# A change to a kernel

A Trainium2 kernel in raw Bass. Each change is traced through the code before it is run; then its result is given, and at the end why.

## The inputs

From the reference program:

~~~python
D_MODEL = 1024
BATCH = 1
SEQ = 512
DEPTH = 1
HEAD_DIM = 64
ATTN_SCALE = HEAD_DIM ** -0.5
SWA_Q_HEADS = 8
SWA_KV_HEADS = 2
SWA_GROUP = SWA_Q_HEADS // SWA_KV_HEADS
SWA_WINDOW = 128
SWA_BLOCK = 128
MOBA_HEADS = 8
MOBA_BLOCK = 256
MOBA_TOPK = 3
MOBA_Q_CHUNK = 32
NUM_BUCKETS = 32
MAX_EXACT = NUM_BUCKETS // 2
MAX_DISTANCE = 2048
N_ATTN_HEADS = SWA_Q_HEADS + MOBA_HEADS
SWA_Q_W = SWA_Q_HEADS * HEAD_DIM
SWA_KV_W = SWA_KV_HEADS * HEAD_DIM
MOBA_W = MOBA_HEADS * HEAD_DIM
N_BRANCHES = 2
IN_WIDTHS = (SWA_Q_W, SWA_KV_W, SWA_KV_W, MOBA_W, MOBA_W, MOBA_W, D_MODEL, D_MODEL)
IN_TOTAL = SWA_Q_W + 2 * SWA_KV_W + 3 * MOBA_W + N_BRANCHES * D_MODEL
D_FF = 4 * D_MODEL
N_MOD = 6
RMS_EPS = 1e-6
DEPTH_2 = 2
CHUNK = 64
N_A = DEPTH_2 // 2
N_B = DEPTH_2 - N_A
CONV_WIDTH = 3
N_HEADS = 16
HEAD_DIM_2 = D_MODEL // N_HEADS
D_FF_2 = -(-8 * D_MODEL // (3 * 256)) * 256
Q_BLOCK = 128
LN_EPS = 1e-5
DEEPNORM_ALPHA = (2.0 * DEPTH_2) ** 0.25
def setup_inputs(seed=0):
    out = dict(first_inputs(seed))
    for name, value in second_inputs(seed + 1).items():
        if name != "x":
            out[name + "_2"] = value
    return out
def setup_inputs(seed=0):
    import zlib
    import numpy as np
    out = dict(_drawn_inputs(seed))
    spreads = {}
    factors = {'norm1_g': 8.0,
     'norm2_g': 3.367,
     'attn_sinks': 64.0,
     'final_g': 2.922,
     'b_ada_2': 4.093,
     'w_ada_kv_2': 2.913,
     'b_ada_kv_2': 8.0,
     'w_k_2': 5.517,
     'w_f_2': 8.0,
     'b_f_2': 8.0,
     'attn_w_q_2': 5.52}
    for name, (base, spread) in spreads.items():
        noise = np.random.default_rng([zlib.crc32(name.encode()), seed]).standard_normal(out[name].shape)
        drawn = base * np.exp(spread * noise) if base else spread * noise
        out[name] = __import__('jax').numpy.asarray(drawn.astype(out[name].dtype))
    for name, factor in factors.items():
        out[name] = (out[name] * factor).astype(out[name].dtype)
    return out
~~~

## The kernel

This version passes the check below. Parts that the changes do not touch are left out, as marked.

~~~python
import math
from contextlib import ExitStack
import numpy as np
import concourse.bass as bass
from concourse import mybir
F = mybir.dt.float32
R = mybir.dt.float32r
ALU = mybir.AluOpType
ACT = mybir.ActivationFunctionType
P = 128
T = 512
D = 1024
KT = D // P
# ... lines 14 to 19 left out
NW = 2
NRAW = 2
# ... lines 22 to 33 left out
SKEW = P * 648
# ... lines 35 to 55 left out
class Signal:
    def __init__(self, sem):
        self.sem, self.n, self.at = sem, 0, {}
    def up(self, *event, by=1):
        self.n += by
        return self.also(*event, by=by)
    def also(self, *event, by=1):
        assert self.at.setdefault(event, self.n) == self.n, event
        return by
# ... lines 65 to 67 left out
    def wait_ge(self, signal, *event):
        if self.counting:
            return
        value = signal.at[event]
        if value > self.met.get(signal.sem.name, 0):
            self.met[signal.sem.name] = value
            self.eng.wait_ge(signal.sem, value)
# ... lines 75 to 81 left out
SLOTS = []
# ... lines 83 to 86 left out
ROLE = {}
# ... lines 88 to 90 left out
def plan_ffn2(l):
    gate, up, down = (f"{w}{l}" for w in ("gate", "up", "down"))
# ... lines 93 to 99 left out
        for hf in range(2):
# ... lines 101 to 108 left out
    for hf in range(2):
# ... lines 110 to 148 left out
def mlp_bank(f, hf):
    return hf if f == 7 else (f + hf) % 2
# ... lines 151 to 171 left out
    kind, slot = job
# ... lines 173 to 271 left out
ADA_SUMS, ADA_LOADS, ADA_REST, ADA_BUF = {}, {}, {}, {}
def stream_ada():
    nxt = ADA_STREAM
    for name, first, hold, end, rate, nbuf in ADA_PARTS:
# ... lines 276 to 295 left out
def build(nc, a, out_t, scratch):
    with ExitStack() as ctx:
# ... lines 298 to 301 left out
        banks = ctx.enter_context(nc.psum_tensor("ps", [P, 8 * T], F))
        psum = [banks[:, T * i:T * (i + 1)] for i in range(8)]
        x_t = sb(ctx, [KT, T], F)
        raw = sb(ctx, [NRAW, 2048], F)
        WH = sb(ctx, [NW, 2048], R)
        WL = sb(ctx, [NW, 2048], R)
# ... lines 308 to 316 left out
        ada_mem, norm_mem = {}, {}
# ... lines 318 to 370 left out
        with ExitStack() as ph:
            Q2 = sb(ph, [16, T], R)
# ... lines 373 to 393 left out
        def ada_buffer(j):
            part, i = ADA_BUF[j]
# ... lines 396 to 404 left out
        col4 = cols[:, 56:64]
        X = [x_t[:, k, :] for k in range(KT)]
        HH = halves(H_t)
        hq = halves(KVt[:, 0:8192].rearrange("p (s k n) -> p s k n", s=2, k=KT))
# ... lines 409 to 414 stand in the diff
        bias_b = [xf[:, 2560:3072], xf[:, 3072:3584]]
        vt_b = X[7]
        AF = xf[:, 2560:3072]
        z1, z2, z3 = (xf[0:32, 512 * i:512 * (i + 1)] for i in range(3))
# ... lines 419 to 469 left out
        def mcol(v, k):
            return mods[:, v * 8 + k:v * 8 + k + 1]
        def slot_view(t, n):
            kt, w = SHAPE[SLOTS[n][0]]
            return t[:, n % NW, :].rearrange("p (kt n) -> p kt n", kt=kt)
        V0, V1 = 6, 12
        def head1(h):
            if h < 8:
                t, g = h // 2, h // 4
                kv = KV1[0]
                return dict(kind="swa", sink=small[:, h:h + 1], q=Qa[:, h, :], qt=("qa", t),
# ... lines 481 to 483 left out
                            r0=64 * (h % 2), s0=64 * g, table=h, width=256)
# ... lines 485 to 522 left out
        mm, = signals("matmul_group_done")
# ... lines 524 to 527 left out
        x_in = signals("x0_landed x1_landed xr0_landed xr1_landed")
# ... lines 529 to 538 left out
        a_evac, a_hi, a_norm, a_exp, a_gate = signals("act_evacuated act_hi_half act_norm_step act_probabilities act_forget")
        d_cols, d_ada, d_lo, d_evac, x_res, d_norm, d_soft, d_fox = signals(
            "dve_columns dve_ada_sum dve_lo_half dve_evacuated residual_added dve_norm_step dve_softmax_step dve_forget")
        p_lo, p_sum, p_ew, p_x, p_zero, p_fox = signals(
# ... lines 543 to 546 left out
        def ada_landed(j):
            part, i = ADA_BUF[j]
# ... lines 549 to 562 left out
        def program_pe(pe, on):
            slot, freed = [0], {}
# ... lines 565 to 569 left out
            def claim(b):
                for signal, event in freed.pop(b, ()):
                    on.wait_ge(signal, *event)
            def mm3(o, wh, wl, xh, xl, first, last):
                pe.matmul(o, wh, xh, start=first, stop=False)
                pe.matmul(o, wh, xl, start=False, stop=False)
                return pe.matmul(o, wl, xh, start=False, stop=last)
            def of_h(site):
                return lambda k: (HH[0][:, k, :], HH[1][:, k, :], [(lows_of(site), (site, k))])
            def highs_first(s, n, src, bset, name):
                hi, lo = slot_view(WH, n), slot_view(WL, n)
                for kt in range(4):
                    xh, xl, ready = src(kt)
                    on.wait_ge(a_hi, name, kt)
                    for i in range(4):
                        if kt == 0:
                            claim(4 * bset + i)
                        pe.matmul(psum[4 * bset + i][:, :], hi[:, kt, blocks[i]], xh, start=kt == 0, stop=False)
                    for i in range(4):
                        pe.matmul(psum[4 * bset + i][:, :], lo[:, kt, blocks[i]], xh, start=False, stop=False)
                    for signal, event in ready:
                        on.wait_ge(signal, *event)
                    for i in range(4):
                        ins = pe.matmul(psum[4 * bset + i][:, :], hi[:, kt, blocks[i]], xl, start=False, stop=False)
# ... lines 594 to 600 stand in the diff
                    if normed and not s:
                        highs_first(s, n, src, bset, normed)
# ... lines 603 to 622 stand in the diff
                            if i == 1 and mid:
                                mid()
                    else:
                        for kt in ks:
                            for i in range(4):
                                ins = tile(i, kt, kt == 0, final and kt == ks[3])
                                if final and kt == ks[3]:
                                    ins.then_inc(mm.sem, mm.up(*key, i))
                                    freed[4 * bset + i] = frees(i)
                            if kt == 2 and first:
                                first()
                        if not final:
                            ins.then_inc(mm.sem, mm.up("slot", n))
                        else:
                            mm.also("slot", n)
            def norm_shift(site, spare, signal, *event):
                claim(spare)
                on.wait_ge(signal, *event)
                pe.matmul(psum[spare][:, :], ones, X[0], start=True, stop=True).then_inc(mm.sem, mm.up(site, "shift"))
# ... lines 642 to 646 left out
            def norm_finish(site, layer, acc, rs_last):
                m = norm_mem[site]
                q, d, r = psum[3], psum[7], psum[5]
                idle = site != "n1"
                claim(3)
                if layer:
# ... lines 653 to 665 stand in the diff
                    pe.matmul(d[:, :], ones, m["dsum"], start=True, stop=True).then_inc(mm.sem, mm.up(site, "mean"))
                    freed[7] = [(d_norm, (site, "centred", 7))]
                else:
                    on.wait_ge(acc, "acc", site, 6 if idle else 7)
                    for i, c in enumerate(blocks):
                        ins = pe.matmul(q[:, i:i + 1], m["acc"][:, c], ones[:, 0:1], start=i == 0, stop=not idle,
# ... lines 672 to 679 stand in the diff
                    if idle:
                        idle_products(1)
                freed[3] = [(a_norm, (site, "root"))]
                claim(5)
                on.wait_ge(d_norm, site, "recip")
                for i, c in enumerate(blocks):
# ... lines 686 to 749 left out
            def job_unit(name, n, i, u, bank, site):
                hi, lo = slot_view(WH, n), slot_view(WL, n)
# ... lines 752 to 763 left out
                else:
                    on.wait_ge(lows_of(site), site, u)
                    ins = mm3(psum[bank][:, :], hi[:, u, blocks[i]], lo[:, u, blocks[i]], HH[0][:, u, :], HH[1][:, u, :],
                              u == 0, u == 7)
                if u == 7:
                    ins.then_inc(mm.sem, mm.up("job", n, i))
# ... lines 770 to 785 stand in the diff
                    ins.then_inc(mm.sem, mm.up("op", k))
                    if k % 2:
                        mm.also("slot", n)
                    freed[bank] = [(x_res, ("op", k))]
# ... lines 790 to 814 left out
            on.wait_ge(d_cols, "neg")
# ... lines 816 to 847 left out
            for hf in range(2):
                if hf:
                    gemm_a("w_in", 0, 2304 + 512, 2, of_h("h1"), 0, ("ga", 1), lambda i: [(a_evac, ("ga", 1, i))])
                gemm_a("w_branch_a", 0, 512 * hf, 1, of_a, 1, ("ya", hf), lambda i, hf=hf: [(d_evac, ("ya", hf, i))])
                gemm_a("w_in", 0, 3328 + 512 * hf, 2, of_h("h1"), 0, ("gb", hf), lambda i, hf=hf: [(a_evac, ("gb", hf, i))])
                gemm_a("w_branch_b", 0, 512 * hf, 1, of_b, 1, ("yb", hf), lambda i, hf=hf: [(d_evac, ("yb", hf, i))])
# ... lines 854 to 860 stand in the diff
                if what == "in":
                    gemm_a("w_mlp_in", 0, 512 * f, 2, of_h("h2"), f % 2, ("mi", f), lambda i, f=f: [(a_evac, ("mi", f, i))],
                           normed=None if f else "h2")
                    continue
# ... lines 865 to 871 stand in the diff
            at_end("pe", 3, mm)
            for hf in range(2):
                gemm_a("conv_w_in_2", 0, 1024 + 512 * hf, 2, of_h("h3"), hf, ("gc", hf), lambda i, hf=hf: [(a_evac, ("gc", hf, i))],
                       normed=None if hf else "h3", mid=(lambda: norm_shift("n4", 3, p_x, "n3", 0)) if hf else None)
                gemm_a("conv_w_in_2", 0, 2048 + 512 * hf, 2, of_h("h3"), 1 - hf, ("cv", hf), lambda i, hf=hf: [(d_evac, ("cv", hf, i))])
                gemm_a("conv_w_in_2", 0, 512 * hf, 2, of_h("h3"), hf, ("gb2", hf), lambda i, hf=hf: [(d_evac, ("gb2", hf, i))])
# ... lines 878 to 884 stand in the diff
                l = ROLE[n][0]
                take(*SLOTS[n])
                b = bank_set(n)
                hi, lo = slot_view(WH, n), slot_view(WL, n)
# ... lines 889 to 905 left out
                on.wait_ge(d_in, "lo", l, 3)
# ... lines 907 to 921 left out
            def ffn2(l, site, h):
                def hidden(f, k):
                    return hidden_of(l, f)[:, 0, k % 4, :], hidden_of(l, f)[:, 1, k % 4, :]
                def down4():
                    n = take("C", f"down{l}", 2560, 0)
                    slot_lo(on, n)
                    hi, lo = slot_view(WH, n), slot_view(WL, n)
                    for hf in range(2):
                        for kt in range(2):
                            on.wait_ge(d_lo, "act2", l, 4, kt)
                            for i in range(4):
# ... lines 933 to 937 left out
                                if kt == 1:
                                    ins.then_inc(mm.sem, mm.up("dn", l, 4, hf, i))
# ... lines 940 to 944 left out
                while slot[0] in ROLE and ROLE[slot[0]][0] == l:
                    n = slot[0]
                    what, f, part = ROLE[n][1:]
                    if in_products(n):
                        if (what, f, part) == ("gate", 5, 0):
                            norm_shift(site, 3, x_res, "dn", l, 3, 0)
                        seven_products(n)
                    elif what == "down4":
                        down4()
# ... lines 954 to 960 stand in the diff
            mm.also("end of h4")
            norm_finish("n5", True, d_norm, "times")
            at_end("pe", 5, mm)
            def forget():
                claim(0)
# ... lines 966 to 972 left out
            for hf in range(2):
                gemm_a("attn_w_q_2", 0, 512 * hf, 2, lambda k: (hq[0][:, k, :], hq[1][:, k, :], [(d_lo, ("hq", k))]), hf,
                       ("q2", hf), lambda i, hf=hf: [(d_lo, ("q2", 4 * hf + i))], first=forget if hf else None,
                       normed=None if hf else "hq")
# ... lines 977 to 1025 left out
        def places_of_values(name, bank, pair):
            vv = v_view(kv_of[name])
            src = psum[bank][:, :].rearrange("p (t n) -> p t n", t=2)
# ... lines 1029 to 1042 left out
        def turned_free(on, st, h, g):
            if h:
                last = {"causal": g, "swa": 2 * g + 1}[heads[st][h - 1]["kind"]]
# ... lines 1046 to 1065 left out
        def program_act(act, on):
            slot = [0]
            def convert(n):
# ... lines 1069 to 1071 left out
                act.activation(WH[:, n % NW, :], raw[:, n % NRAW, :], ACT.Copy).then_inc(w_hi.sem, w_hi.up("slot", n))
            def piece(n, c):
# ... lines 1074 to 1077 left out
                act.activation(WH[:, n % NW, s], raw[:, n % NRAW, s], ACT.Copy).then_inc(w_hi.sem, w_hi.up("slot", n, c))
            def take(count):
                for _ in range(count):
                    slot[0] += 1
                    if slot[0] < len(SLOTS) and slot[0] not in PIECED:
                        convert(slot[0])
            def square(site, k, signal, *event):
# ... lines 1085 to 1090 stand in the diff
                dst = m["sq"][(k - 1) % 2] if k else m["acc"]
                act.activation(dst, X[k], ACT.Square).then_inc(a_norm.sem, a_norm.up(site, "sq", k))
            def root(site, layer, eps):
                v, q = col4[:, 0:4], psum[3]
                if layer:
                    on.wait_ge(mm, site, "means")
                    act.activation(col4[:, 4:8], psum[1][:, 0:4], ACT.Square).then_inc(a_norm.sem, a_norm.up(site, "squared"))
                    on.wait_ge(d_norm, site, "var")
                    act.activation(v, v, ACT.Sqrt, bias=eps).then_inc(a_norm.sem, a_norm.up(site, "root"))
                else:
                    on.wait_ge(mm, site, "sums")
                    act.activation(v, q[:, 0:4], ACT.Sqrt, bias=eps).then_inc(a_norm.sem, a_norm.up(site, "root"))
            def shift(site, spare):
                on.wait_ge(mm, site, "shift")
                act.activation(norm_mem[site]["s"], psum[spare][:, :], ACT.Copy, scale=8.0).then_inc(
                    a_norm.sem, a_norm.up(site, "shift"))
            def modulate(site, name, k, src, A, B, fold, dst):
# ... lines 1108 to 1110 left out
                on.wait_ge(d_cols, *fold)
                on.wait_ge(d_norm, site, "times", k)
                if name in H_FREE:
                    on.wait_ge(mm, H_FREE[name])
                act.activation(dst[0][:, k, :], src, ACT.Identity, bias=B[:, k:k + 1], scale=A[:, k:k + 1]).then_inc(
# ... lines 1116 to 1118 left out
                act.activation(b, src, ACT.Identity, bias=B[:, k:k + 1], scale=A[:, k:k + 1]).then_inc(
                    a_norm.sem, a_norm.up(site, "mod", name, k))
# ... lines 1121 to 1123 left out
            def normed(site, name, A, B, fold, src=None):
# ... lines 1125 to 1139 left out
            def evacuate(name, n, i, bank):
# ... lines 1141 to 1145 left out
                    act.activation(sg_b[k], psum[bank][:, :], ACT.Copy).then_inc(a_evac.sem, a_evac.up("gate", k))
# ... lines 1147 to 1149 left out
                else:
                    kv_free(on, name)
                    on.wait_ge(mm, "job", n, i)
                    src, hi, lo = places_of_values(name, bank, i)
# ... lines 1154 to 1162 left out
            def attention(st, tiles_done, turns_done):
                tile, turn = tiles_done, turns_done
                for step in moved(stage_steps[st], ACT_MOVES[st]):
# ... lines 1166 to 1182 left out
                    elif what == "t":
                        h, g = step[1:]
                        src, hi, lo = weights_turned(st, h, g, 2 + turn % 2)
# ... lines 1186 to 1323 left out
            def ffn2(l, site):
# ... lines 1325 to 1347 left out
                for n in sorted(n for n in ROLE if ROLE[n][0] == l):
                    what, f, part = ROLE[n][1:]
# ... lines 1350 to 1385 left out
                                a_turn.sem, a_turn.up("hi", l, i))
# ... lines 1387 to 1460 left out
        def program_dve(dve, on):
# ... lines 1462 to 1465 left out
                    w_lo_d.sem, w_lo_d.up("slot", n))
# ... lines 1467 to 1471 left out
                    ins.then_inc(w_lo_d.sem, w_lo_d.up("slot", n))
# ... lines 1473 to 1495 left out
            def silu(which, *parts):
                on.wait_ge(a_norm, "silu", which)
# ... lines 1498 to 1502 left out
            def mod_bias(col0, n, vcol):
                ada_summed(on, ada_columns(col0, n)[-1])
                on.wait_ge(vec_in, "landed")
                dve.tensor_tensor(mods[:, col0:col0 + n], mods[:, col0:col0 + n], vec[:, vcol:vcol + n], ALU.add).then_inc(
                    d_cols.sem, d_cols.up("mod", col0))
            def fold(name, A, B, v_shift, v_scale, g, b, *mod):
                on.wait_ge(d_cols, "mod", *mod)
                dve.scalar_tensor_tensor(out=A, in0=mod8(v_scale), scalar=1.0, in1=g, op0=ALU.add, op1=ALU.mult)
                if b is None:
                    dve.tensor_copy(B, mod8(v_shift)).then_inc(d_cols.sem, d_cols.up("fold", name))
                    return
                dve.scalar_tensor_tensor(out=B, in0=mod8(v_scale), scalar=1.0, in1=b, op0=ALU.add, op1=ALU.mult).then_inc(
                    d_cols.sem, d_cols.up("scale", name))
                on.wait_ge(d_cols, "scale", name)
                dve.tensor_tensor(B, B, mod8(v_shift), ALU.add).then_inc(d_cols.sem, d_cols.up("fold", name))
            def scaled_cols(name, A, B, g, b, *x_done):
                on.wait_ge(*x_done)
                dve.tensor_scalar(A, g, ALPHA, None, ALU.mult)
                dve.tensor_scalar(B, b, ALPHA, None, ALU.mult).then_inc(d_cols.sem, d_cols.up("x", name))
            def residual(k, bank, gate, mod, event, *before):
                on.wait_ge(*before)
                on.wait_ge(d_cols, "mod", mod)
# ... lines 1525 to 1535 stand in the diff
                if k > 1:
                    on.wait_ge(d_norm, "acc", site, k - 1)
                dve.tensor_tensor(m["acc"], m["acc"], m["sq"][(k - 1) % 2], ALU.add).then_inc(
                    d_norm.sem, d_norm.up("acc", site, k))
            def shift(site, *before):
                on.wait_ge(a_norm, site, "shift")
                for k in range(KT):
                    on.wait_ge(*before[k])
                    dve.tensor_tensor(X[k], X[k], norm_mem[site]["s"], ALU.subtract).then_inc(
                        d_norm.sem, d_norm.up(site, "shifted", k))
            def roots(site, layer):
                v = col4[:, 0:4]
                if layer:
                    on.wait_ge(a_norm, site, "squared")
                    on.wait_ge(mm, site, "sums")
                    dve.tensor_tensor(v, psum[3][:, 0:4], col4[:, 4:8], ALU.subtract).then_inc(
                        d_norm.sem, d_norm.up(site, "var"))
                on.wait_ge(a_norm, site, "root")
                dve.reciprocal(v, v).then_inc(d_norm.sem, d_norm.up(site, "recip"))
            def low(site, name, k):
                bufs, order = norm_buffers(site), HALVES[site]
                b, dst = bufs[order.index((name, k)) % len(bufs)], HALVES_OF.get(name, HH)
                on.wait_ge(a_norm, site, "mod", name, k)
                dve.tensor_tensor(dst[1][:, k, :], b, dst[0][:, k, :].bitcast(F), ALU.subtract).then_inc(
                    d_lo.sem, d_lo.up(name, k))
            def normed(site, name, layer=False, tm=None, x_before=None):
                def centre(k):
                    on.wait_ge(mm, site, "mean")
                    on.wait_ge(*x_before(k))
                    dve.tensor_tensor(X[k], X[k], psum[7][:, :], ALU.subtract).then_inc(
                        d_norm.sem, d_norm.up(site, "centred", k))
# ... lines 1567 to 1603 left out
            def evacuate(name, i, bank):
# ... lines 1605 to 1610 left out
                else:
                    src, hi, lo = places_of_values(name, bank, i)
# ... lines 1613 to 1643 left out
            def attention(st, tiles_done, turns_done):
                tile, turn, scored = tiles_done, turns_done, 0
                for step in moved(stage_steps[st], DVE_MOVES[st]):
# ... lines 1647 to 1658 left out
                    elif what == "t":
                        h, g = step[1:]
                        src, hi, lo = weights_turned(st, h, g, 2 + turn % 2)
# ... lines 1662 to 1682 left out
                dve.tensor_tensor(mods[:, r], mods[:, r], vec[:, r], ALU.add).then_inc(d_cols.sem, d_cols.up("mod", "scale", j))
# ... lines 1684 to 1688 left out
                    dve.tensor_tensor(X[k], X[k], psum[5][:, :], ALU.mult).then_inc(d_norm.sem, d_norm.up("n1", "times", k))
# ... lines 1690 to 1743 left out
            for hf in range(2):
                if hf:
                    mod_bias(24, 16, VCOL["ada_b"] + 24)
                    fold("h2", cA, cB, 3, 4, vec8("norm2_g"), None, 24)
                take(2)
                for i in range(4):
# ... lines 1750 to 1755 stand in the diff
            roots("n2", False)
            normed("n2", "h2", tm=norm_mem["n2"]["tm"])
            for j in ADA_REST["branch"]:
                ada_sum(j)
# ... lines 1760 to 1763 left out
            for what, f in MLP_ORDER:
# ... lines 1765 to 1779 left out
                end = f == 7
                if end:
# ... lines 1782 to 1784 left out
                    dve.memset(cD, 0.0).then_inc(d_cols.sem, d_cols.up("x", "n3"))
                    fold("h3", cE, cF, V0, V0 + 1, vec8("final_g"), None, 48)
                for hf in range(2):
# ... lines 1788 to 1792 left out
                        mod_bias(40 + 4 * hf, 4, VCOL["ada_b"] + 40 + 4 * hf)
                    if hf == 0 and not end:
                        sums_at(n)
                    for i in range(4):
# ... lines 1797 to 1802 stand in the diff
                            add("n3", k - 1)
            roots("n3", False)
            normed("n3", "h3", x_before=lambda k: (x_res, "mo", 7, k))
            for j in ADA_REST["mlp"]:
# ... lines 1807 to 1836 left out
            fold("h4", cA, cB, V0 + 3, V0 + 4, vec8("ln1_g_2"), vec8("ln1_b_2"), 48)
            scaled_cols("n4", cC, cD, vec8("ln1_g_2"), vec8("ln1_b_2"), p_x, "n3", 7)
            for hf in range(2):
                take(2)
                for i in range(4):
# ... lines 1842 to 1853 stand in the diff
                ada_sum(j)
            at_end("dve", 4, d_ada if ADA_REST["conv"] else d_lo)
            def ffn2(l, site, mod, x_before, before):
                V = 6 + 6 * l
                def raw_lo(n, part):
                    on.wait_ge(w_hi, "raw", n, part)
                    dve.tensor_tensor(raw_part(WL, n, part), raw_part(raw, n, part), raw_part(WH, n, part).bitcast(F),
                                      ALU.subtract).then_inc(w_lo_d.sem, w_lo_d.up("raw", n, part))
# ... lines 1862 to 1877 left out
                def first(n):
                    on.wait_ge(a_evac, "first product", n)
                    on.wait_ge(mm, "product", n, 6)
                    if ROLE[n][1] == "up":
                        on.wait_ge(a_hi, "act2", l, *(ROLE[UP_BEFORE[n]][2:] if UP_BEFORE[n] is not None else (0, 3)))
                    dve.tensor_tensor(joined(n)[:, 0:512].rearrange("p (a n) -> p a n", a=2), doubled(first_b[l]),
                                      two_regions(bank_set(n), 1, 2), ALU.add).then_inc(d_join.sem, d_join.up("first", n))
                def second(n):
                    on.wait_ge(mm, "product", n, 7)
                    on.wait_ge(d_join, "first", n)
# ... lines 1888 to 1903 left out
                def hidden_lo(n):
                    f, p = ROLE[n][2:]
                    on.wait_ge(a_hi, "act2", l, f, p)
                    hi, lo = (hidden_of(l, f)[:, s, 2 * p:2 * p + 2, :].rearrange("p a n -> p (a n)") for s in range(2))
# ... lines 1908 to 1918 left out
                def down(f, k, bank):
                    if f == 0:
                        last = (p_x, x_before, k)
                    elif f == 4:
                        last = (d_norm, site, "shifted", k)
                    else:
                        last = (x_res, "dn", l, f - 1, k)
                    residual(k, bank, mcol(V + 5, k), mod, ("dn", l, f, k // 4, k % 4), *last).then_inc(
                        x_res.sem, x_res.up("dn", l, f, k))
# ... lines 1928 to 1932 left out
                            d_norm.sem, d_norm.up(site, "shifted", k))
                for n in sorted(n for n in ROLE if ROLE[n][0] == l):
                    what, f, part = ROLE[n][1:]
# ... lines 1936 to 1963 left out
                    if (what, f, part) == ("up", 0, 0):
                        for i in (0, 2, 1, 3):
                            on.wait_ge(a_turn, "hi", l, i)
                            dve.tensor_tensor(turned_t[l][:, 1, i, :, :], turned_f[l][:, i, :, :],
                                              turned_t[l][:, 0, i, :, :].bitcast(F), ALU.subtract).then_inc(
                                d_in.sem, d_in.up("lo", l, i))
# ... lines 1970 to 1984 left out
                                d_evac.sem, d_evac.up("up", l, 0, i))
                            low_half(hidden_t[l][:, 1, i, :], b, hidden_t[l][:, 0, i, :], "act2", l, 0, i)
                    if what == "down4":
                        for k in range(KT):
                            down(4, k, k)
                    if what == "down":
# ... lines 1991 to 2003 stand in the diff
            def last_dn(l, site):
                return lambda k: (x_res, "dn", l, 5, k)
            def fox_cols():
                g2, b2 = vec8("ln2_g_2"), vec8("ln2_b_2")
# ... lines 2008 to 2010 left out
                on.wait_ge(p_x, "n4", 7)
# ... lines 2012 to 2031 left out
            on.wait_ge(mm, "end", "q")
# ... lines 2033 to 2041 left out
            dve.scalar_tensor_tensor(out=z3, in0=z3, scalar=2.0, in1=e1, op0=ALU.add, op1=ALU.mult).then_inc(
                d_fox.sem, d_fox.up("gate"))
            on.wait_ge(d_fox, "gate")
# ... lines 2045 to 2051 left out
            dve.tensor_tensor(z3, fr, fhi[0:32, :].bitcast(F), ALU.subtract).then_inc(d_fox.sem, d_fox.up("lo"))
            on.wait_ge(d_fox, "lo")
# ... lines 2054 to 2063 left out
            on.wait_ge(a_gate, "bf", 0)
            attention(2, 4, 0)
            at_end("dve", 6, d_lo)
            fold("h6", cA, cB, V1 + 3, V1 + 4, vec8("ln1_g_2", 1), vec8("ln1_b_2", 1), 96)
            scaled_cols("n6", cC, cD, vec8("ln1_g_2", 1), vec8("ln1_b_2", 1), p_x, "n5", 7)
# ... lines 2069 to 2074 stand in the diff
                    add("n6", k - 1)
            project(0, 6)
            take(1)
            shift("n6", (x_res, "op", 0), *[(keep_in[k // 2], "landed") for k in range(1, KT)])
            take(1)
            for k, bank in ((1, 7), (2, 0), (3, 1)):
                project(k, bank)
            for k, bank in ((4, 2), (5, 4)):
                project(k, bank)
# ... lines 2084 to 2091 stand in the diff
            ffn2(1, "n7", 96, "n6", None)
            def centre(k):
                dve.tensor_tensor(X[k], X[k], psum[7][:, :], ALU.subtract).then_inc(
                    d_norm.sem, d_norm.up("n7", "centred", k))
            on.wait_ge(mm, "n7", "mean")
            on.wait_ge(x_res, "dn", 1, 5, 7)
            for k in (0, 1, 2, 5):
                centre(k)
            on.wait_ge(a_norm, "n7", "rs")
            for k, ahead in ((0, 6), (1, 7), (2, 3), (3, 4), (4, None)):
                on.wait_ge(d_norm, "n7", "centred", k)
                dve.tensor_tensor(X[k], X[k], psum[5][:, :], ALU.mult).then_inc(d_norm.sem, d_norm.up("n7", "times", k))
                if ahead:
                    centre(ahead)
        def program_pool(pool, on):
            slot, last_piece = [0], []
            def piece(n, c):
# ... lines 2109 to 2111 left out
                pool.tensor_tensor(WL[:, n % NW, s], raw[:, n % NRAW, s], WH[:, n % NW, s].bitcast(F), ALU.subtract).then_inc(
                    w_lo_p.sem, w_lo_p.up("slot", n, c))
# ... lines 2114 to 2122 left out
            def ada_load(j):
# ... lines 2124 to 2126 left out
                signal = ada_landed(j)
                pool.dma_start(ada_buffer(j).rearrange("p (a k) -> p a k", a=2),
                               a[name][row:row + 256, :].rearrange("(a p) k -> p a k", p=P)).then_inc(
                    signal.sem, signal.up("landed", j, by=16))
# ... lines 2131 to 2135 left out
                    pool.tensor_tensor(d, d, X[k], ALU.add).then_inc(p_sum.sem, p_sum.up("dsum", site, k))
                else:
                    pool.tensor_copy(d, X[k]).then_inc(p_sum.sem, p_sum.up("dsum", site, k))
# ... lines 2139 to 2147 left out
            def start(st, h):
                if st == 1:
# ... lines 2150 to 2154 left out
                    src = bass.AP(tensor=skew.tensor, offset=hd["table"] * SKEW + P - 1, ap=[[pitch, P], [1, hd["width"]]])
                    signal = bias_in[h % 2]
# ... lines 2157 to 2197 left out
                pool.tensor_tensor(HH[1][:, k, :], norm_buffers("n1")[k % 2], HH[0][:, k, :].bitcast(F), ALU.subtract).then_inc(
                    p_lo.sem, p_lo.up("h1", k))
# ... lines 2200 to 2225 left out
                wf_in.sem, wf_in.up("landed", by=16))
# ... lines 2227 to 2341 left out
        def program_sp(sp, on):
            slot = [0]
            def load(n):
                kind, w, r0, c0 = SLOTS[n]
                kt, nn = SHAPE[kind]
                signal = raw_in[n % NRAW]
# ... lines 2348 to 2353 left out
                    signal.sem, signal.up("landed", n, by=16))
            def ada_load(j):
                name, row = ADA[j][0], ADA[j][1]
                signal = ada_landed(j)
                part, i = ADA_BUF[j]
# ... lines 2359 to 2365 left out
                    signal.sem, signal.up("landed", j, by=16))
# ... lines 2367 to 2379 left out
                    x_in[hf].sem, x_in[hf].up("landed", by=16))
# ... lines 2381 to 2405 left out
                    x_in[2 + hf].sem, x_in[2 + hf].up("landed", by=16))
# ... lines 2407 to 2422 left out
                    keep_in[j].sem, keep_in[j].up("landed", by=16))
# ... lines 2424 to 2436 left out
        for signal in every:
# ... lines 2438 to 2454 left out
def kernel(**inputs):
# ... lines 2456 to 2487 left out
    scratch = {"table": nc.dram_tensor("bias_rows", (16, ROW), F, kind="Internal").ap(),
               "skew": nc.dram_tensor("skew", (16, SKEW), F, kind="Internal").ap(),
# ... lines 2490 to 2493 left out
~~~

## The check

Each version is built for the chip and then run in the instruction-level simulator with its race detector on. The run must end, and the outputs must be finite and agree with the reference within bounds. A version can fail by a data race, a semaphore race, a deadlock, NaN or inf, wrong values, a read of memory that it has not written, or a refusal by the build. The simulator fills memory that was never written with NaN and refuses most reads of bytes that still belong to an earlier tile.

## Change 1, to the kernel above

~~~diff
--- before.py
+++ after.py
@@ -409,6 +409,7 @@
         xf = x_t[:, :, :].rearrange("p k n -> p (k n)")
         cs_first = banks[:, T:3 * T]
         blocks = [slice(i * P, (i + 1) * P) for i in range(4)]
+        token_halves = [slice(0, 256), slice(256, T)]
         skew, table = scratch["skew"], scratch["table"]
         x_keep = scratch["x"][:, :].rearrange("(kt p) n -> p kt n", p=P)
         sp_b = [xf[:, 0:1280], xf[:, 1280:2560]]
@@ -594,7 +595,7 @@
                 ins.then_inc(mm.sem, mm.up("slot", n))
             def of_tile(t, name, *more):
                 return lambda k: (t[:, 0, k, :], t[:, 1, k, :], [(d_lo, (name, *more, k))])
-            def gemm_a(w, r0, c0, nslots, src, bset, key, frees, last="i", mid=None, first=None, normed=None):
+            def gemm_a(w, r0, c0, nslots, src, bset, key, frees, last="i", mid=None, first=None, normed=None, halved=False):
                 for s in range(nslots):
                     n = take("A", w, r0 + 512 * s, c0)
                     slot_lo(on, n)
@@ -603,20 +604,27 @@
                         continue
                     hi, lo = slot_view(WH, n), slot_view(WL, n)
                     final = s == nslots - 1
-                    def tile(i, kt, begin, end):
+                    def tile(i, kt, begin, end, t=slice(0, T)):
                         xh, xl, ready = src(kt)
                         for signal, event in ready:
                             on.wait_ge(signal, *event)
                         if kt == 0:
                             claim(4 * bset + i)
                         c = blocks[i]
-                        return mm3(psum[4 * bset + i][:, :], hi[:, kt % 4, c], lo[:, kt % 4, c], xh, xl, begin, end)
+                        return mm3(psum[4 * bset + i][:, t], hi[:, kt % 4, c], lo[:, kt % 4, c], xh[:, t], xl[:, t], begin, end)
                     ks = range(4 * s, 4 * s + 4)
                     if final and last == "i":
                         for i in range(4):
-                            for kt in ks:
-                                ins = tile(i, kt, kt == 0, kt == ks[3])
-                            ins.then_inc(mm.sem, mm.up(*key, i))
+                            if i == 3 and halved:
+                                for h, t in enumerate(token_halves):
+                                    for kt in ks:
+                                        ins = tile(i, kt, kt == 0, kt == ks[3] and (nslots == 1 or h == 1), t)
+                                    ins.then_inc(mm.sem, mm.up(*key, i, h))
+                                mm.also(*key, i)
+                            else:
+                                for kt in ks:
+                                    ins = tile(i, kt, kt == 0, kt == ks[3])
+                                ins.then_inc(mm.sem, mm.up(*key, i))
                             if i == 3:
                                 mm.also("slot", n)
                             freed[4 * bset + i] = frees(i)
@@ -653,13 +661,13 @@
                     if idle:
                         idle_products(3)
                     claim(1)
-                    on.wait_ge(acc, "dsum", site)
                     for i, c in enumerate(blocks):
+                        on.wait_ge(acc, "dsum", site, i // 2)
                         ins = pe.matmul(psum[1][:, i:i + 1], m["dsum"][:, c], ones[:, 0:1], start=True, stop=True)
                     ins.then_inc(mm.sem, mm.up(site, "means"))
                     freed[1] = [(a_norm, (site, "squared"))]
-                    on.wait_ge(acc, "acc", site, 7)
                     for i, c in enumerate(blocks):
+                        on.wait_ge(acc, "acc", site, 7, i // 2)
                         ins = pe.matmul(q[:, i:i + 1], m["acc"][:, c], ones[:, 0:1], start=True, stop=True)
                     ins.then_inc(mm.sem, mm.up(site, "sums"))
                     claim(7)
@@ -672,8 +680,8 @@
                                         skip_group_check=True)
                     if idle:
                         idle_products(1)
-                        on.wait_ge(a_norm, site, "sq", 7)
                         for i, c in enumerate(blocks):
+                            on.wait_ge(a_norm, site, "sq", 7, i // 2)
                             ins = pe.matmul(q[:, i:i + 1], m["sq"][0][:, c], ones[:, 0:1], start=False, stop=True,
                                             skip_group_check=True)
                     ins.then_inc(mm.sem, mm.up(site, "sums"))
@@ -770,16 +778,25 @@
                     freed[bank] = job_frees(name, i)
                     if i == 1:
                         mm.also("slot", n)
-            def o_unit(n, k, kt, bank):
+            def o_unit(n, k, kt, bank, t=slice(0, T)):
                 if kt == 0:
                     slot_lo(on, n)
                     claim(bank)
                 for h in (2 * kt, 2 * kt + 1):
                     on.wait_ge(d_lo, "out", 2, h)
                 c = blocks[k % 2]
-                return mm3(psum[bank][:, :], slot_view(WH, n)[:, kt, c], slot_view(WL, n)[:, kt, c], Q2[:, 2 * kt, :],
-                           Q2[:, 2 * kt + 1, :], kt == 0, kt == 7)
+                return mm3(psum[bank][:, t], slot_view(WH, n)[:, kt, c], slot_view(WL, n)[:, kt, c], Q2[:, 2 * kt, t],
+                           Q2[:, 2 * kt + 1, t], kt == 0, kt == 7)
             def o_tile(n, k, kts, bank):
+                if k == 7:
+                    for h, t in enumerate(token_halves):
+                        for kt in kts:
+                            ins = o_unit(n, k, kt, bank, t)
+                        ins.then_inc(mm.sem, mm.up("op", k, h))
+                    mm.also("op", k)
+                    mm.also("slot", n)
+                    freed[bank] = [(x_res, ("op", k))]
+                    return
                 for kt in kts:
                     ins = o_unit(n, k, kt, bank)
                 if kts[-1] == 7:
@@ -854,7 +871,7 @@
             mm.also("end of h1")
             for hf in range(2):
                 gemm_a("w_out", 0, 512 * hf, 2, of_tile(MG, "mg"), hf, ("wo", hf),
-                       lambda i, hf=hf: [(x_res, ("wo", 4 * hf + i))], "i" if hf else "k")
+                       lambda i, hf=hf: [(x_res, ("wo", 4 * hf + i))], "i" if hf else "k", halved=hf == 1)
             norm_finish("n2", False, d_norm, "times")
             at_end("pe", 2, mm)
             for what, f in MLP_ORDER:
@@ -865,7 +882,8 @@
                 for hf in range(2):
                     gemm_a("w_mlp_out", 512 * f, 512 * hf, 1,
                            lambda k, f=f: (AC3[f % 2][:, 0, k % 4, :], AC3[f % 2][:, 1, k % 4, :], [(d_lo, ("act", f, k % 4))]),
-                           mlp_bank(f, hf), ("mo", f, hf), lambda i, f=f, hf=hf: [(x_res, ("mo", f, 4 * hf + i))])
+                           mlp_bank(f, hf), ("mo", f, hf), lambda i, f=f, hf=hf: [(x_res, ("mo", f, 4 * hf + i))],
+                           halved=f == 7 and hf == 1)
                 mm.also("used", "act", f)
             mm.also("end of h2")
             norm_finish("n3", False, d_norm, "times")
@@ -878,7 +896,7 @@
             mm.also("end of h3")
             for hf in range(2):
                 gemm_a("conv_w_out_2", 0, 512 * hf, 2, of_tile(YC, "yc"), hf, ("co", hf),
-                       lambda i, hf=hf: [(x_res, ("co", 4 * hf + i))])
+                       lambda i, hf=hf: [(x_res, ("co", 4 * hf + i))], halved=hf == 1)
             norm_finish("n4", True, d_norm, "times")
             at_end("pe", 4, mm)
             def seven_products(n):
@@ -954,7 +972,7 @@
                     else:
                         gemm_a(f"down{l}", SLOTS[n][2], 512 * part, 1,
                                lambda k: (*hidden(f, k), [(d_lo, ("act2", l, f, k % 4))]), part, ("dn", l, f, part),
-                               lambda i: [(x_res, ("dn", l, f, 4 * part + i))], "ki"[part])
+                               lambda i: [(x_res, ("dn", l, f, 4 * part + i))], "ki"[part], halved=f == 5 and part == 1)
                         if part:
                             mm.also("used", "act2", l, f)
             ffn2(0, "n5", "h4")
@@ -1085,6 +1103,14 @@
                 m = norm_mem[site]
                 if k == 5:
                     act.activation(cols[:, 4:5], rmse, ACT.Sqrt)
+                if k == 7 and site != "n1":
+                    for h, t in enumerate(token_halves):
+                        on.wait_ge(signal, *event, h)
+                        on.wait_ge(d_norm, "acc", site, 5)
+                        act.activation(norm_mem[site]["sq"][0][:, t], X[7][:, t], ACT.Square).then_inc(
+                            a_norm.sem, a_norm.up(site, "sq", 7, h))
+                    a_norm.also(site, "sq", 7)
+                    return
                 on.wait_ge(signal, *event)
                 if k >= 3:
                     on.wait_ge(d_norm, "acc", site, k - 2)
@@ -1525,11 +1551,25 @@
                 on.wait_ge(mm, *event)
                 return dve.scalar_tensor_tensor(out=X[k], in0=psum[bank][:, :], scalar=gate, in1=X[k], op0=ALU.mult,
                                                 op1=ALU.add)
-            def sum7(site, *event):
-                d = norm_mem[site]["dsum"]
-                on.wait_ge(x_res, *event)
-                on.wait_ge(p_sum, "dsum", site, 6)
-                dve.tensor_tensor(d, d, X[7], ALU.add).then_inc(d_norm.sem, d_norm.up("dsum", site))
+            def last_tile(site, layer, bank, gate, mod, event, key, *x_done):
+                m = norm_mem[site]
+                on.wait_ge(*x_done)
+                on.wait_ge(d_cols, "mod", mod)
+                for h, t in enumerate(token_halves):
+                    x = X[7][:, t]
+                    on.wait_ge(mm, *event, h)
+                    dve.scalar_tensor_tensor(out=x, in0=psum[bank][:, t], scalar=gate, in1=x, op0=ALU.mult,
+                                             op1=ALU.add).then_inc(x_res.sem, x_res.up(*key, h))
+                    if layer:
+                        on.wait_ge(x_res, *key, h)
+                        on.wait_ge(p_sum, "dsum", site, 6)
+                        dve.tensor_tensor(m["dsum"][:, t], m["dsum"][:, t], x, ALU.add).then_inc(
+                            d_norm.sem, d_norm.up("dsum", site, h))
+                        on.wait_ge(a_norm, site, "sq", 7, h)
+                        on.wait_ge(d_norm, "acc", site, 6)
+                        dve.tensor_tensor(m["acc"][:, t], m["acc"][:, t], m["sq"][0][:, t], ALU.add).then_inc(
+                            d_norm.sem, d_norm.up("acc", site, 7, h))
+                x_res.also(*key)
             def add(site, k):
                 m = norm_mem[site]
                 on.wait_ge(a_norm, site, "sq", k)
@@ -1750,6 +1790,8 @@
                     k = 4 * hf + i
                     if k == 7:
                         add("n2", 6)
+                        last_tile("n2", False, 7, mcol(2, 7), 16, ("wo", 1, 3), ("wo", 7), x_in[3], "landed")
+                        continue
                     residual(k, k, mcol(2, k), 16, ("wo", hf, i), x_in[2 + hf], "landed").then_inc(x_res.sem, x_res.up("wo", k))
                     if 2 <= k < 7:
                         add("n2", k - 1)
@@ -1797,6 +1839,8 @@
                         k = 4 * hf + i
                         if end and k == 7:
                             add("n3", 6)
+                            last_tile("n3", False, 4 * mlp_bank(7, 1) + 3, mcol(5, 7), 44, ("mo", 7, 1, 3), ("mo", 7, 7), x_res, "mo", 6, 7)
+                            continue
                         residual(k, 4 * mlp_bank(f, hf) + i, mcol(5, k), 40 + 4 * hf, ("mo", f, hf, i), x_res,
                                  *(("mo", f - 1, k) if f else ("wo", k))).then_inc(x_res.sem, x_res.up("mo", f, k))
                         if end and 2 <= k < 7:
@@ -1842,12 +1886,12 @@
                     k = 4 * hf + i
                     if k == 7:
                         add("n4", 6)
+                        last_tile("n4", True, 7, mcol(V0 + 2, 7), 48, ("co", 1, 3), ("co", 7), d_norm, "n4", "shifted", 7)
+                        continue
                     residual(k, k, mcol(V0 + 2, k), 48, ("co", hf, i), d_norm, "n4", "shifted", k).then_inc(
                         x_res.sem, x_res.up("co", k))
                     if 2 <= k < 7:
                         add("n4", k - 1)
-            sum7("n4", "co", 7)
-            add("n4", 7)
             roots("n4", True)
             normed("n4", "h4", True, x_before=lambda k: (x_res, "co", k))
             for j in ADA_REST["conv"]:
@@ -1991,13 +2035,14 @@
                         for k in range(4 * part, 4 * part + 4):
                             if f == 5 and k == 7:
                                 add(site, 6)
+                                last_tile(site, True, 7, mcol(V + 5, 7), mod, ("dn", l, 5, 1, 3), ("dn", l, 5, 7),
+                                          x_res, "dn", l, 4, 7)
+                                continue
                             down(f, k, k)
                             if f == 5 and 2 <= k < 7:
                                 add(site, k - 1)
                             if f == 5 and k == 5 and slot[0] < len(SLOTS):
                                 convert_half(slot[0], 0)
-                sum7(site, "dn", l, 5, 7)
-                add(site, 7)
                 if slot[0] < len(SLOTS):
                     convert_half(slot[0], 1)
                 roots(site, True)
@@ -2069,6 +2114,8 @@
             def project(k, bank):
                 if k == 7:
                     add("n6", 6)
+                    last_tile("n6", True, bank, mcol(V1 + 2, 7), 96, ("op", 7), ("op", 7), d_norm, "n6", "shifted", 7)
+                    return
                 residual(k, bank, mcol(V1 + 2, k), 96, ("op", k),
                          *((d_norm, "n6", "shifted", k) if k else (keep_in[0], "landed"))).then_inc(x_res.sem, x_res.up("op", k))
                 if 2 <= k < 7:
@@ -2084,8 +2131,6 @@
             take(1)
             for k, bank in ((6, 6), (7, 0)):
                 project(k, bank)
-            sum7("n6", "op", 7)
-            add("n6", 7)
             roots("n6", True)
             normed("n6", "h6", True, x_before=lambda k: (x_res, "op", k) if k else (d_norm, "n6", "shifted", 0))
             at_end("dve", 7, d_lo)
~~~

### Trace

1. The hunks, in order.
 - `token_halves` = columns 0:256 and 256:512.
 - `gemm_a` gains `halved`. Its `tile` slices the PSUM output and `xh`, `xl`. Tile i = 3 of the final slot runs as two column halves, with `mm.up(*key, 3, h)` for each, then `mm.also(*key, 3)`.
 - `norm_finish`, layer case: the dsum and acc waits move into the block loops with index `i // 2`. Non-layer idle case: the same for `sq 7`.
 - `o_unit` takes `t`; `o_tile` for k = 7 runs in halves on one bank.
 - Calls with `halved`: `wo` hf 1, `mo` f 7 hf 1, `co` hf 1, `dn` f 5 part 1.
 - ACT `square` for k = 7 (site not n1) is halved into `sq[0]`.
 - DVE: `sum7` is removed and `last_tile` added, touching X[7], dsum, acc and the bank of tile 7. It is called for n2, n3, n4, ffn2 and n6, and the old `sum7` and `add(…, 7)` calls go.

2. Names and counts. For `wo`, hf 1, i 3, the old code made one increment named ("wo", 1, 3). The new code makes two, named ("wo", 1, 3, 0) and ("wo", 1, 3, 1), and `also` binds ("wo", 1, 3) to the second value. If mm stands at N before, the values are N+1, N+2 and N+2. `mm.also("slot", n)` then binds N+2 as well, which is after all reads of that weight slot. `last_tile` waits on `*event, h` with event ("wo", 1, 3), so the names match. For `mo` the event is ("mo", 7, 1, 3), for `co` ("co", 1, 3), for `dn` ("dn", l, 5, 1, 3), and for `op` ("op", 7). All are raised by the matching PE call.

3. x_res names. `last_tile` raises (*key, 0) and (*key, 1), and `x_res.also(*key)` binds the whole-tile name to the second. `freed[4 * bset + 3]` asks for ("wo", 7), so the bank is released only after both halves have been read. ACT waits `signal, *event, h`; its call lines are left out, but with the whole-tile name as the event it reaches the half names.

4. Could the sums cycle? DVE order for a layer site is residual half 0, dsum half 0, acc half 0, then the same for half 1. ACT's `sq 7, 0` needs only residual half 0 and `acc 5`; `add(site, 6)` precedes `last_tile`. PE enters `norm_finish` after both halves of tile 7 have been issued, so DVE's wait for mm half 1 never depends on those sums. For blocks i = 0, 1, 2, 3, `i // 2` gives 0, 0, 1, 1, and block i covers columns 128i to 128i+127, inside the matching half. No cycle.

5. Is `sq[0]` safe? (7-1) % 2 = 0, and the previous user is k = 5, whose add is `acc 5`. ACT waits on exactly that. `add(…, 6)` reads `sq[1]`, a different buffer. The acc half is added after `acc 6` and after `sq 7, h`, which restores the waits carried by the removed `add(…, 7)`. dsum still waits for `p_sum` dsum 6 and for the x_res half. This closes.

6. Accumulation bits. With nslots = 2 (`wo`, `co`), slot 0 runs kt 0..3 at full width with start at kt 0; slot 1 runs kt 4..7 in halves with start false. Bits are set on all 512 columns, so each half adds. With nslots = 1 (`mo`, `dn`), half 0 starts at kt 0 and stops at the last kt, then half 1 starts again. The Trainium skill's PSUM page says a `first_mm` matmul clears the bits of the whole bank and not the data, so the finished half 0 keeps its sums, and half 1 overwrites and then adds. `o_tile` behaves the same way if its `kts` covers 0..7 in one call; the calling lines are left out. Values hold.

7. Correction to any view that step 6 settles the bank: who else touches it between the two halves? Take `wo` hf 1: bset = 1, i = 3, bank 7. The PE issues for h = 0 the kts 4, 5, 6, 7, three matmuls each: 12 matmuls on `psum[7][:, 0:256]`, the last incrementing mm to N+1. Next, with no wait on DVE between, it issues 12 matmuls on `psum[7][:, 256:512]`. The only waits in `tile` are the `d_lo` ones for `mg`, already met by the first half, and `claim` runs only when kt == 0, so not here.

8. DVE side of the same moment. `last_tile("n2", False, 7, …)` does `on.wait_ge(mm, *event, h)` with h = 0, met at N+1, then `scalar_tensor_tensor(… in0=psum[bank][:, t] …)` reading bank 7, columns 0:256, on all 128 partitions. Its bytes are disjoint from the PE's, but the bank is the same and so is every quadrant. No semaphore separates this read from the twelve writes to columns 256:512; those writes only precede the wait for N+2.

9. Does disjointness of columns close it? The Trainium skill's PSUM page says a TensorE write and a VectorE read on one bank and 32-partition quadrant collide even at disjoint columns, that hardware does not arbitrate, and that guarding goes by bank, not by address. The old code waited for ("wo", 1, 3), after all writes to bank 7, so that read had the bank alone. The new wait for half 0 drops this order. Here the overlap is the very aim: DVE works on half 0 while PE fills half 1.

10. Remaining sites. `mo` uses bank 4·`mlp_bank(7, 1)`+3 = 7, `co` bank 7, `dn` bank 7, and `op` k 7 bank 0 by `for k, bank in ((6, 6), (7, 0))`. Each has the same unordered pair. In `wo` and `co`, half 0 is also read while `stop` is still false, since `nslots == 1 or h == 1` is false at h = 0; the skill says hardware allows a synchronised read in mid group.

11. Operand legality. 256 fp32 columns start at byte 0 or 1024 of a 2048-byte bank, both 4-byte aligned. The outputs stay in one bank, and DVE takes one PSUM input plus X[7] in SBUF. Nothing to refuse here.

12. Weighing. Names, counts, sums and accumulation close. What stays open is the bank pair first met at `wo` hf 1, bank 7: PE writing half 1 beside DVE reading half 0. It is unordered on every schedule, and is likely to overlap unless DVE comes more than twelve matmuls late. The forecast is a PSUM bank conflict reported as a race. The doubt is whether the detector judges by bank or only by bytes, in which case the version would probably pass.

Verdict before the run: it fails with a data race (chance of passing: 24 in 100).

### Result

The version failed with a data race.

~~~text
PsumBankConflict: PSUM bank conflict (core 0): DVE READ(ps) and the earlier PE WRITE(ps) both use PSUM bank 7, partitions 0-31, and nothing orders them: the earlier instruction is PE instruction #1782 and engine DVE is only synchronized with PE instructions through #1770.
Prior Instruction I-2623 :  PE Matmult out=[dt.float32@ps_set+3840:[[4096, 128], [1, 256]]] in=[dt.float32r@t41_set+3840:[[8192, 128], [1, 256]], dt.float32r@t4_set+1920:[[4096, 128], [1, 128]]] start_tensor_calc=False stop_tensor_calc=True tile_size=(128, 128) tile_position=(0, 0)  update:S[matmul_group_done]++1
Current Instruction I-15200 : DVE TensorScalarPtr wait:S[matmul_group_done]>=244 out=[dt.float32@t1_set+3584:[[4096, 128], [1, 256]]] in=[dt.float32@ps_set+3584:[[4096, 128], [1, 256]], dt.float32@t9_set+23:[[160, 128], [1, 1]], dt.float32@t1_set+3584:[[4096, 128], [1, 256]]] op0=AluOpType.mult reverse0=False op1=AluOpType.add reverse1=False apply_transpose=False is_tensor_scalar_addr=False is_scalar_tensor_tensor=True is_tensor_tensor_scan=False negate_second_output=False  update:S[residual_added]++1
~~~

## Trying a fix

Steps 7 to 9 found it. PE instruction #1782 writes bank 7 from offset 3840 (half 1). The DVE read at 3584 (half 0) waits only for `matmul_group_done` at 244, synchronized through #1770, so the twelve matmuls between are unordered with it.

~~~diff
--- before.py
+++ after.py
@@ -1558,5 +1558,5 @@
                 for h, t in enumerate(token_halves):
                     x = X[7][:, t]
-                    on.wait_ge(mm, *event, h)
+                    on.wait_ge(mm, *event)
                     dve.scalar_tensor_tensor(out=x, in0=psum[bank][:, t], scalar=gate, in1=x, op0=ALU.mult,
                                              op1=ALU.add).then_inc(x_res.sem, x_res.up(*key, h))
~~~

The whole-tile name is bound by `also` to the half 1 increment, 245 here, so both DVE reads follow every write of the tile's bank at all five call sites, `op` included. PE issues both halves without waiting for `last_tile`, so no cycle appears. Residual, square and sums still run by halves; only the read beside the PE writes is dropped. The remaining risk is a second fault in those half-tile waits or in left-out lines. Chance of passing: 87 in 100.

The patched version passed the check.

The pass confirms that waiting for the last write of the tile's bank closes the race, though no chip ran it. The patch cures the fault. It gives up the overlap of DVE's half 0 read with PE's half 1, so the halved products in `gemm_a` and `o_tile` no longer release DVE early. Residual, square and sums stay halved. `last_tile` serves every site, so no other place needs mending; with the tile split by columns, keeping the overlap would take a second bank.

## Why change 1 failed

The deciding rule is in the Trainium skill's PSUM page: two engines must be kept apart by bank and 32-partition quadrant, not by address, so disjoint columns of one bank still collide. Before the change, `residual` waited for the whole tile's increment, raised after the last write to the bank. On a chip, overlapping accesses would raise `PSUM_COLLISION` and mostly return wrong read data.

The trace in hindsight. The forecast was right, and steps 7 to 9 decided it; they hold. The result settles the doubt in step 12, "whether the detector judges by bank or only by bytes": it judges by bank. Steps 3 and 6 rested partly on left-out lines, the ACT call and the calls of `o_tile`. The failing run stopped at the first site, so the further sites of step 10 were not reached there; the patched version ran them with the wait for the whole tile and passed.

To carry over. When a PSUM tile's wait is split by columns so that VectorE can start on the first part, check whether TensorE may still be writing the rest of that bank in the same 32-partition quadrants. Disjoint columns do not separate the two engines; another bank, disjoint quadrants or a semaphore order between the accesses does.
